# Per-head attention scores and value products: the 128-wide fp32r cases recast as 256-wide matmuls over adjacent high and low halves, with the halves joined on VectorE

A Trainium2 kernel in raw Bass, reviewed for correctness before it was run.

## The reference

~~~python
import jax, jax.numpy as jnp
from jax import lax
import numpy as np
D_MODEL = 2048
BATCH = 1
SEQ = 512
DEPTH = 1
CHUNK = 64
Q_BLOCK = 128
SB_HEADS = 8
SB_HEAD_DIM = 128
SB_WIDTH = SB_HEADS * SB_HEAD_DIM
SA_HEADS = 8
SA_HEAD_DIM = 128
SA_WIDTH = SA_HEADS * SA_HEAD_DIM
IDX_HEADS = 16
IDX_DIM = 64
TOPK_MAX = 256
RMS_EPS = 1e-6
IN_WIDTH = 4 * SB_WIDTH + 4 * SA_WIDTH + IDX_HEADS * IDX_DIM + IDX_DIM + IDX_HEADS + 2 * D_MODEL
kernel_name = "hybrid_stickbreak_dsa_gated_block"
def _split_points():
    sizes = [SB_WIDTH] * 4 + [SA_WIDTH] * 4 + [IDX_HEADS * IDX_DIM, IDX_DIM, IDX_HEADS, D_MODEL, D_MODEL]
    return [int(c) for c in np.cumsum(sizes)[:-1]]
def rms_norm(x, g):
    xf = x.astype(jnp.float32)
    y = xf * lax.rsqrt(jnp.mean(xf * xf, axis=-1, keepdims=True) + RMS_EPS)
    return (y * g.astype(jnp.float32)).astype(x.dtype)
def alibi_slopes(n_heads):
    return jnp.exp2(-8.0 * (jnp.arange(n_heads, dtype=jnp.float32) + 1.0) / n_heads)
def stick_breaking_attention(q, k, v):
    b, s, h, dh = q.shape
    scale = dh ** -0.5
    kpos = jnp.arange(s)
    def block(i):
        start = i * Q_BLOCK
        qb = lax.dynamic_slice_in_dim(q, start, Q_BLOCK, axis=1)
        qpos = start + jnp.arange(Q_BLOCK)
        z = jnp.einsum('bqhd,bshd->bhqs', qb, k).astype(jnp.float32) * scale
        strict = kpos[None, :] < qpos[:, None]
        log_keep = jnp.where(strict, jax.nn.log_sigmoid(-z), 0.0)
        after = lax.cumsum(log_keep, axis=3, reverse=True) - log_keep
        w = jnp.where(strict, jnp.exp(jax.nn.log_sigmoid(z) + after), 0.0)
        return jnp.einsum('bhqs,bshd->bqhd', w.astype(v.dtype), v)
    out = lax.map(block, jnp.arange(s // Q_BLOCK))
    return jnp.moveaxis(out, 0, 1).reshape(b, s, h, dh)
def indexed_sparse_attention(q, k, v, q_idx, k_idx, w_idx):
    b, s, h, dh = q.shape
    n_sel = min(TOPK_MAX, s // 4)
    kpos = jnp.arange(s)
    slopes = alibi_slopes(h)
    def block(i):
        start = i * Q_BLOCK
        qpos = start + jnp.arange(Q_BLOCK)
        visible = kpos[None, :] < (qpos[:, None] // CHUNK + 1) * CHUNK
        qi = lax.dynamic_slice_in_dim(q_idx, start, Q_BLOCK, axis=1)
        wi = lax.dynamic_slice_in_dim(w_idx, start, Q_BLOCK, axis=1).astype(jnp.float32) * IDX_HEADS ** -0.5
        dots = jnp.einsum('bqhd,bsd->bqhs', qi, k_idx).astype(jnp.float32) * IDX_DIM ** -0.5
        score = jnp.einsum('bqhs,bqh->bqs', jax.nn.relu(dots), wi)
        score = jnp.where(visible[None], score, -jnp.inf)
        top_val, top_idx = lax.top_k(score, n_sel)
        valid = jnp.isfinite(top_val)
        kg = jax.vmap(lambda kk, ii: kk[ii])(k, top_idx)
        vg = jax.vmap(lambda vv, ii: vv[ii])(v, top_idx)
        qb = lax.dynamic_slice_in_dim(q, start, Q_BLOCK, axis=1)
        logits = jnp.einsum('bqhd,bqkhd->bhqk', qb, kg).astype(jnp.float32) * dh ** -0.5
        dist = jnp.abs(qpos[None, :, None] - top_idx).astype(jnp.float32)
        logits = logits - slopes[None, :, None, None] * dist[:, None]
        logits = jnp.where(valid[:, None], logits, -jnp.inf)
        p = jax.nn.softmax(logits, axis=-1)
        return jnp.einsum('bhqk,bqkhd->bqhd', p.astype(v.dtype), vg)
    out = lax.map(block, jnp.arange(s // Q_BLOCK))
    return jnp.moveaxis(out, 0, 1).reshape(b, s, h, dh)
def setup_inputs(seed: int = 0) -> dict:
    key = jax.random.key(seed)
    ks = jax.random.split(key, 7)
    x = jax.random.normal(ks[0], (BATCH, SEQ, D_MODEL), jnp.float32)
    norm_gain = 1.0 + 0.01 * jax.random.normal(ks[1], (DEPTH, D_MODEL), jnp.float32)
    w_in = jax.random.normal(ks[2], (DEPTH, D_MODEL, IN_WIDTH), jnp.float32) * D_MODEL ** -0.5
    w_branch_sb = jax.random.normal(ks[3], (DEPTH, SB_WIDTH, D_MODEL), jnp.float32) * SB_WIDTH ** -0.5
    w_branch_sa = jax.random.normal(ks[4], (DEPTH, SA_WIDTH, D_MODEL), jnp.float32) * SA_WIDTH ** -0.5
    w_out = jax.random.normal(ks[5], (DEPTH, D_MODEL, D_MODEL), jnp.float32) * D_MODEL ** -0.5
    final_norm_gain = 1.0 + 0.01 * jax.random.normal(ks[6], (D_MODEL,), jnp.float32)
    return {"x": x, "norm_gain": norm_gain, "w_in": w_in, "w_branch_sb": w_branch_sb,
            "w_branch_sa": w_branch_sa, "w_out": w_out, "final_norm_gain": final_norm_gain}
def reference(x, norm_gain, w_in, w_branch_sb, w_branch_sa, w_out, final_norm_gain):
    b, s, _ = x.shape
    h = x
    splits = _split_points()
    for layer in range(DEPTH):
        u = rms_norm(h, norm_gain[layer])
        proj = jnp.einsum('bsd,de->bse', u, w_in[layer])
        (q_sb, k_sb, v_sb, z_sb, q_sa, k_sa, v_sa, z_sa,
         q_ix, k_ix, w_ix, g_sb, g_sa) = jnp.split(proj, splits, axis=-1)
        o_sb = stick_breaking_attention(q_sb.reshape(b, s, SB_HEADS, SB_HEAD_DIM),
                                        k_sb.reshape(b, s, SB_HEADS, SB_HEAD_DIM),
                                        v_sb.reshape(b, s, SB_HEADS, SB_HEAD_DIM))
        y_sb = jnp.einsum('bse,ed->bsd', o_sb.reshape(b, s, SB_WIDTH) * jax.nn.silu(z_sb), w_branch_sb[layer])
        o_sa = indexed_sparse_attention(q_sa.reshape(b, s, SA_HEADS, SA_HEAD_DIM),
                                        k_sa.reshape(b, s, SA_HEADS, SA_HEAD_DIM),
                                        v_sa.reshape(b, s, SA_HEADS, SA_HEAD_DIM),
                                        q_ix.reshape(b, s, IDX_HEADS, IDX_DIM), k_ix, w_ix)
        y_sa = jnp.einsum('bse,ed->bsd', o_sa.reshape(b, s, SA_WIDTH) * jax.nn.silu(z_sa), w_branch_sa[layer])
        mixed = jax.nn.sigmoid(g_sb) * y_sb + jax.nn.sigmoid(g_sa) * y_sa
        h = h + jnp.einsum('bsd,de->bse', mixed, w_out[layer])
    return rms_norm(h, final_norm_gain)
_drawn_inputs = setup_inputs
def setup_inputs(seed=0):
    import zlib
    import numpy as np
    out = dict(_drawn_inputs(seed))
    spreads = {}
    factors = {'norm_gain': 3.462, 'final_norm_gain': 5.574}
    for name, (base, spread) in spreads.items():
        noise = np.random.default_rng([zlib.crc32(name.encode()), seed]).standard_normal(out[name].shape)
        drawn = base * np.exp(spread * noise) if base else spread * noise
        out[name] = __import__('jax').numpy.asarray(drawn.astype(out[name].dtype))
    for name, factor in factors.items():
        out[name] = (out[name] * factor).astype(out[name].dtype)
    return out
~~~

## The kernel before

This version passed the check below.

Parts that the change does not touch are left out, as marked.

~~~python
from contextlib import ExitStack
import concourse.bass as bass
from concourse import mybir
D_MODEL, SEQ = 2048, 512
HEADS, HD = 8, 128
IDX_HEADS, IDX_DIM = 16, 64
TOPK = min(256, SEQ // 4)
EPS = 1e-6
P = 128
QT = SEQ // P
KT = D_MODEL // P
CW = 512
NS = KT // 2
RING = 4
LEAD = 2
BIG = 1e30
HIDDEN, TAKEN = -3.0e38, -3.4e38
COL_SB = 0
COL_QIX = 8 * HEADS * HD
COL_KIX = COL_QIX + IDX_HEADS * IDX_DIM
KW = IDX_DIM + IDX_HEADS
COL_GATE = COL_KIX + KW
C_QIX, C_SB, C_SA, C_GATE, C_BRANCH, C_OUT, C_END = 0, 2, 10, 18, 26, 30, 34
C_LAST = C_END - 1
SHARED = 3
WK = [SEQ - P * i for i in range(QT)]
OK = [sum(WK[:i]) for i in range(QT)]
WQ = [P * (i + 1) for i in range(QT)]
OQ = [sum(WQ[:i]) for i in range(QT)]
TRI = sum(WK)
SQ = 32
BLOCKS = TRI // P
BK = [OK[i] // P for i in range(QT)]
SMALL = 1024
def build(nc, x, norm_gain, w_in, w_branch_sb, w_branch_sa, w_out, final_gain, out):
    F, R, I = mybir.dt.float32, mybir.dt.float32r, mybir.dt.int32
    ALU, ACT, AX = mybir.AluOpType, mybir.ActivationFunctionType, mybir.AxisListType
    ds = bass.ds
    place = {}
    def at(name, shape, dt, offset):
# ... lines 41 to 46 left out
    TILE = 4 * SEQ
    region("u_hi", KT * TILE)
    region("u_lo", KT * TILE)
    region("area", 32 * TILE)
    region("stage", 2 * 2 * TILE)
    region("w_hi", RING * 2 * TILE)
    region("w_lo", RING * 2 * TILE)
    work = region("work", 11 * TILE + 2 * 4 * TRI)
    region("small", SMALL)
    region("far", 4 * TRI)
    region("const", 4 * 4 * P)
    region("late", 5 * 1024)
    assert top[0] <= nc.sbuf_usable_end, top[0]
    u_hi = at("u_hi", [KT, SEQ], R, place["u_hi"])
    u_lo = at("u_lo", [KT, SEQ], R, place["u_lo"])
    hres = at("hres", [QT, D_MODEL], F, place["u_hi"])
    area = at("area", [32, SEQ], F, place["area"])
    area_r = at("area_r", [32, SEQ], R, place["area"])
    xs = at("xs", [QT, D_MODEL], F, place["area"])
    stage = at("stage", [2, 2, CW], F, place["stage"])
    w_hi = at("w_hi", [RING, 2, CW], R, place["w_hi"])
    w_lo = at("w_lo", [RING, 2, CW], R, place["w_lo"])
    qh, ql, kh, kl, vh, vl = [at(n, [SEQ], R, work + i * TILE)
                              for i, n in enumerate(["qh", "ql", "kh", "kl", "vh", "vl"])]
    x_hi = at("x_hi", [QT, BLOCKS, SQ], R, work + 6 * TILE)
    x_lo = at("x_lo", [QT, BLOCKS, SQ], R, work + 6 * TILE + 4 * TRI)
    x_in = at("x_in", [QT, BLOCKS, SQ], F, work + 6 * TILE + 4 * TRI)
    p_sa = at("p_sa", [QT, SEQ], F, work + 6 * TILE)
    turned = at("turned", [QT, BLOCKS, SQ], F, place["late"])
    w2 = work + 6 * TILE + 8 * TRI
    eb = at("eb", [QT, SEQ], F, w2)
    og = at("og", [SEQ], F, w2 + 4 * TILE)
    ixw = at("ixw", [KT, KW], F, work + 6 * TILE)
    ixw_hi = at("ixw_hi", [KT, KW], R, work + 6 * TILE + 4 * KT * KW)
    ixw_lo = at("ixw_lo", [KT, KW], R, work + 6 * TILE + 8 * KT * KW)
    junk = at("junk", [D_MODEL], F, place["u_lo"] + 12 * TILE)
    gain_rows = at("gain_rows", [P], F, place["late"])
    blank = at("blank", [CW], R, place["late"] + 4 * P)
    rstd_row = at("rstd_row", [SEQ], F, place["late"] + 4 * P + 4 * CW)
    rstd_cols = at("rstd_cols", [QT, P], F, work + 14 * TILE)
    kix_hi = at("kix_hi", [SEQ], R, work)
    kix_lo = at("kix_lo", [SEQ], R, work + TILE)
    kw_t = at("kw_t", [SEQ], F, work + 2 * TILE)
    relu = at("relu", [2, SEQ], F, work + 8 * TILE)
    score = at("score", [2, SEQ], F, work + 10 * TILE)
    dist_i = at("dist_i", [TRI], I, work + 3 * TILE)
    o_first = at("o_first", [4, SEQ], F, w2)
    o_in = at("o_in", [8, SEQ], F, work)
    mix = at("mix", [QT, SEQ], F, work + 8 * TILE)
    mix_sa = at("mix_sa", [SEQ], F, work + 12 * TILE)
    fgain = at("fgain", [D_MODEL], F, place["far"])
    junk2 = at("junk2", [2, CW], F, place["far"] + 4 * D_MODEL)
    assert place["far"] + 4 * D_MODEL + 8 * CW <= top[0]
    hg_last = at("hg_last", [QT, CW], F, work + 12 * TILE)
    last_hi = at("last_hi", [KT - 2 * SHARED, CW], R, place["u_lo"])
    last_lo = at("last_lo", [KT - 2 * SHARED, CW], R, work)
    far = at("far", [TRI], F, place["far"])
    ident = at("ident", [P], F, place["const"])
    hide = at("hide", [P], F, place["const"] + 4 * P)
    neg_one = at("neg_one", [P], F, place["const"] + 8 * P)
    before = at("before", [P], F, place["const"] + 12 * P)
# ... lines 108 to 119 left out
    nmax, psum_p, pinv = [small(n, [QT]) for n in ("nmax", "psum_p", "pinv")]
    slope = small("slope", [HEADS])
    ssq = small("ssq", [QT, 4])
    early = small("early", [QT])
    proj = [nc.alloc_psum_tensor(f"proj{i}", [P, CW], F) for i in range(4)]
    attn = [nc.alloc_psum_tensor(f"attn{i}", [P, CW], F) for i in range(4)]
    kw_bank = attn[3]
    TURN_BANKS = 3
    HEAD_START = 4
    ROW_SLOT = 4
    KEY_SLOTS = {5: (0, 1, 2), 6: (3, 4, 5), 7: (6, 7)}
    def turn_bank(k):
        return attn[k] if k < HEAD_START else attn[(k - HEAD_START) % TURN_BANKS]
    def bank_user(k):
        return k - HEAD_START if k < HEAD_START + TURN_BANKS else k - TURN_BANKS
    def keys_slot(p):
        return [slot for slot, pairs in KEY_SLOTS.items() if p in pairs][0]
    def raw_u(k):
        return by_tile(area[:, 24 + k, :]) if k < KT // 2 else xs[:, :, P * k - D_MODEL // 2:P * k - D_MODEL // 2 + P]
    def by_tile(ap):
        return ap.rearrange("p (i t) -> p i t", i=QT)
    o_dram = nc.dram_tensor("o_scratch", (2 * HEADS, P, SEQ), F, kind="Internal").ap()
# ... lines 142 to 147 left out
    def sem(name):
        return nc.alloc_semaphore(name)
    strip_loaded = [sem("strip_loaded0"), sem("strip_loaded1")]
    strip_hi, strip_lo, strip_used = sem("strip_hi"), sem("strip_lo"), sem("strip_used")
    proj_done, proj_free = sem("proj_done"), sem("proj_free")
    x_loaded = [sem(f"x_loaded{p}") for p in range(NS)]
    gain_loaded, ixw_loaded, consts, masks = sem("gain_loaded"), sem("ixw_loaded"), sem("consts"), sem("masks")
    sumsq, norm_step, rooted = sem("sumsq"), sem("norm_step"), sem("rooted")
    cols_ready, cols_turned, row_ready = sem("cols_ready"), sem("cols_turned"), sem("row_ready")
    first_hi, first_lo = sem("first_hi"), sem("first_lo")
    raw_ready, raw_scaled, un_hi_ready, un_lo_ready = (
        sem("raw_ready"), sem("raw_scaled"), sem("un_hi_ready"), sem("un_lo_ready"))
    gain_turned, gain_ready, blank_ready = sem("gain_turned"), sem("gain_ready"), sem("blank_ready")
    xt_done, u_hi_ready, u_lo_ready = sem("xt_done"), sem("u_hi_ready"), sem("u_lo_ready")
    ixw_hi_ready, ixw_lo_ready, kw_done, kw_scaled = sem("ixw_hi_ready"), sem("ixw_lo_ready"), sem("kw_done"), sem("kw_scaled")
    kix_hi_ready, kix_lo_ready = sem("kix_hi_ready"), sem("kix_lo_ready")
    wix_turned, wix_step, wix_ready, dist_ready, far_ready = sem("wix_turned"), sem("wix_step"), sem("wix_ready"), sem("dist_ready"), sem("far_ready")
    qix_hi_ready = sem("qix_hi_ready")
    dots_done, relu_ready, relu_used, pick_step = sem("dots_done"), sem("relu_ready"), sem("relu_used"), sem("pick_step")
    og_free, qk_hi, qk_lo, v_hi, v_lo = sem("og_free"), sem("qk_hi"), sem("qk_lo"), sem("v_hi"), sem("v_lo")
    z_done, z_masked, e_step, e_ready, sp_ready = sem("z_done"), sem("z_masked"), sem("e_step"), sem("e_ready"), sem("sp_ready")
    hide_ready = sem("hide_ready")
    sp_summed, lw_ready, w_ready = sem("sp_summed"), sem("lw_ready"), sem("w_ready")
    w_low, av_done = sem("w_low"), sem("av_done")
    gate_exp, silu_step, o_ready, o_stored = sem("gate_exp"), sem("silu_step"), sem("o_ready"), sem("o_stored")
    lg_ready, max_ready, p_exp, inv_ready, p_ready = sem("lg_ready"), sem("max_ready"), sem("p_exp"), sem("inv_ready"), sem("p_ready")
    squares_turned, moved, pt_hi = sem("squares_turned"), sem("moved"), sem("pt_hi")
    sigmoid_ready = sem("sigmoid_ready")
    o_loaded = [sem(f"o_loaded{i}") for i in range(4)]
    o_first_hi, o_hi, o_lo = sem("o_first_hi"), sem("o_hi"), sem("o_lo")
    branch_sa_done, attn_free, mix_ready, mix_hi, mix_lo = (
        sem("branch_sa_done"), sem("attn_free"), sem("mix_ready"), sem("mix_hi"), sem("mix_lo"))
    res_loaded, fgain_loaded, h_ready, sq_done, y_stored = (
        sem("res_loaded"), sem("fgain_loaded"), sem("h_ready"), sem("sq_done"), sem("y_stored"))
    y_ready = [sem(f"y_ready{i}") for i in range(4)]
    Y_CUTS = (0, 768, 1280, 1536, D_MODEL)
    def y_part(i, part):
        return hg_last[:, i, :] if part == 3 else hres[:, i, Y_CUTS[part]:Y_CUTS[part + 1]]
    early_step, fin_step = sem("early_step"), sem("fin_step")
    hg_ready, last_done = sem("hg_ready"), sem("last_done")
    SCALE = float(HD) ** -0.5
    HALVES = (slice(0, IDX_DIM), slice(IDX_DIM, P))
    def returned(t):
        return o_first[:, t, :] if t < 4 else o_in[:, (t - 4) % 8, :]
    def bank_done(eng, c, e, strips=NS, done=proj_done, m=None):
        if e < 3:
            eng.wait_ge(done, (c if m is None else m) * 3 + (e + 1))
        else:
            eng.wait_ge(strip_used, c * NS + strips)
    SA_LOOPS = ((0, 4), (4, 6), (6, HEADS))
    V_LOOP = 4
    block = nc.Block()
    with block:
        @block.sync
        def _(sp):
# ... lines 203 to 205 left out
            def load_strip(c, s, src):
                if not (isinstance(c, int) and NS * c + s < 2):
                    sp.wait_ge(strip_lo, c * NS + (s - 1))
                sp.dma_start(stage[:, s % 2, :, :], src).then_inc(strip_loaded[s % 2], 16)
            def load_chunk(c, source, col, moving=False):
                for s in range(NS):
                    load_strip(c, s, source(s)[:, :, ds(col, CW)] if not isinstance(col, int)
                               else source(s)[:, :, col:col + CW])
                    if moving and s == 0:
                        move_squares(c - 1)
            def rows(w):
                return lambda s: w[:, 2 * s:2 * s + 2, :]
            def branch_rows(s):
                return (wsb if s < NS // 2 else wsa)[:, 2 * (s % (NS // 2)):2 * (s % (NS // 2)) + 2, :]
            def first_strip(s):
                load_strip(C_QIX, s, rows(win)(s)[:, :, COL_QIX:COL_QIX + CW])
# ... lines 222 to 235 left out
            def move_squares(c):
                sp.wait_ge(squares_turned, (c + (1 - C_SA)) * QT)
                for a in range(QT):
                    for b in range(QT):
                        sp.dma_start(x_in[SQ * b:SQ * b + SQ, a, :, :], turned[SQ * a:SQ * a + SQ, b, :, :]
                                     ).then_inc(moved, 16)
            with sp.Fori(C_SB, C_SA + 1) as c:
                load_chunk(c, rows(win), c * CW + (COL_SB - C_SB * CW))
            with sp.Fori(C_SA + 1, C_GATE) as c:
                load_chunk(c, rows(win), c * CW + (COL_SB - C_SB * CW), moving=True)
            with sp.Fori(C_GATE, C_BRANCH) as c:
                load_chunk(c, rows(win), c * CW + (COL_GATE - C_GATE * CW), moving=True)
            load_chunk(C_BRANCH, branch_rows, 0, moving=True)
            with sp.Fori(C_BRANCH + 1, C_OUT) as c:
# ... lines 250 to 259 left out
        def _(pool):
# ... lines 261 to 270 left out
            for i in range(QT):
                g.iota(dist_i[:, OQ[i]:OQ[i] + WQ[i]], pattern=[[-1, WQ[i]]], base=P * i,
                       channel_multiplier=1).then_inc(dist_ready, 1)
            pool.nop(nofuse=True).then_inc(og_free, 1)
            def store_head(hh):
                pool.wait_ge(o_ready, hh + 1)
                pool.dma_start(o_dram[ds(hh, 1)].rearrange("a p s -> p (a s)"), og[:, :]).then_inc(o_stored, 16)
                pool.wait_ge(o_stored, hh * 16 + 16)
                pool.nop(nofuse=True).then_inc(og_free, 1)
            with pool.Fori(0, HEADS) as n:
                store_head(n)
# ... lines 282 to 297 left out
        def _(act):
            A = nc.scalar.activation
# ... lines 300 to 378 left out
            def in_second(s):
                def f():
# ... lines 381 to 386 left out
                    if s == 6:
                        act.wait_ge(dist_ready, QT)
                        A(far[:, :], dist_i[:, :], ACT.Abs).then_inc(far_ready, 1)
                        nc.scalar.preload_act_table_set("natural_log_exp_and_others")
                return f
# ... lines 392 to 398 left out
            def relu_step(qi, s):
                def f():
                    for h in (2 * s, 2 * s + 1):
                        n = IDX_HEADS * (qi - 1) + h
                        act.wait_ge(dots_done, n + 1)
                        if n >= 2:
                            act.wait_ge(relu_used, n - 1)
                        A(relu[:, n % 2, 0:WQ[qi]], attn[h % 4][:, 0:WQ[qi]], ACT.Relu).then_inc(relu_ready, 1)
                return f
            for c in range(C_SB, C_SB + 4):
# ... lines 409 to 419 left out
            def stage_qk(hh, q_slot, k_slot):
                def f():
                    act.wait_ge(strip_used, hh * NS + (NS * C_SA - NS + 3))
                    apart()
                    A(qh[:, :], area[:, ds(q_slot, 1), :], ACT.Copy, scale=SCALE).then_inc(qk_hi, 1)
                    A(kh[:, :], area[:, ds(k_slot, 1), :], ACT.Copy).then_inc(qk_hi, 1)
                return f
            def v_high(v_slot):
                A(vh[:, :], area[:, ds(v_slot, 1), :], ACT.Copy).then_inc(v_hi, 1)
            def gate_exp_z(hh, z_slot):
                act.wait_ge(og_free, hh + 1)
                apart()
                A(og[:, :], area[:, ds(z_slot, 1), :], ACT.Exp, scale=-1.0).then_inc(gate_exp, 1)
            def sb_steps(n):
                def e_tile(i):
                    t = eb[:, i, 0:WQ[i]]
                    act.wait_ge(z_masked, n * 4 + i + 1)
                    A(t, attn[i][:, 0:WQ[i]], ACT.Abs).then_inc(e_step, 1)
                    act.wait_ge(e_step, n * 8 + 2 * i + 1)
                    A(t, t, ACT.Exp, scale=-1.0).then_inc(e_step, 1)
# ... lines 440 to 459 left out
            def turned_high(hh):
                act.wait_ge(moved, (hh + 1) * (16 * QT * QT))
                A(x_hi[:, :, :, :], x_in[:, :, :, :], ACT.Copy).then_inc(pt_hi, 1)
            for first, end in SA_LOOPS:
                with act.Fori(first, end) as n:
# ... lines 465 to 513 left out
            def mix_high(c):
                for e in range(4):
                    d = c * 4 + (e - 4 * C_BRANCH)
                    act.wait_ge(mix_ready, d + 1)
                    apart()
                    A(area_r[:, ds(d * 2, 1), :], mix[:, e, :], ACT.Copy).then_inc(mix_hi, 1)
            sig = sigmoid_steps(C_BRANCH)
            chunk(C_BRANCH, [o_high(range(4, 8)), o_high(range(8, 12)), sig[0], o_high(range(12, 16)),
# ... lines 522 to 562 left out
        def _(dve):
            V = nc.vector
# ... lines 565 to 594 left out
            dve.wait_ge(masks, 2)
            V.tensor_scalar(hide[:, :], before[:, :], -1.0, BIG, ALU.add, ALU.mult).then_inc(hide_ready, 1)
            def turned_raw(k):
                dve.wait_ge(xt_done, k + 1)
# ... lines 599 to 636 left out
            def in_first(s):
                def f():
# ... lines 639 to 643 left out
                    if s == 3:
                        dve.wait_ge(sumsq, 2 * QT)
                        V.tensor_tensor(ss[:, :], ssq[:, :, 0], ssq[:, :, 1], ALU.add).then_inc(norm_step, 1)
                        dve.wait_ge(norm_step, 1)
                        rsqrt(slice(0, QT), 1, 1)
# ... lines 649 to 698 left out
            for c in range(C_QIX, C_SB):
                chunk(c, [(in_second if c else in_first)(s) for s in range(NS)])
                for e in range(4):
                    dve.wait_ge(qix_hi_ready, 8 * c + 2 * e + 2)
# ... lines 703 to 707 left out
            def score_step(qi, s):
                w = WQ[qi]
                acc = score[:, qi % 2, 0:w]
                for h in (2 * s, 2 * s + 1):
                    n = IDX_HEADS * (qi - 1) + h
                    dve.wait_ge(relu_ready, n + 1)
                    if h == 0:
                        if n == 0:
                            dve.wait_ge(wix_ready, QT)
                        V.tensor_scalar(acc, relu[:, n % 2, 0:w], wix[:, qi, h:h + 1], None,
                                        ALU.mult).then_inc(relu_used, 1)
                    else:
                        dve.wait_ge(relu_used, n)
                        V.scalar_tensor_tensor(acc, relu[:, n % 2, 0:w], wix[:, qi, h:h + 1], acc,
                                               ALU.mult, ALU.add).then_inc(relu_used, 1)
                if s == NS - 1:
                    dve.wait_ge(relu_used, IDX_HEADS * qi)
                    V.memset(score[0:P // 2, qi % 2, w - P // 2:w], HIDDEN).then_inc(pick_step, 1)
            ROUNDS = TOPK // 8
            PICK = 2 * ROUNDS + 2
            def pick_round(qi, r):
# ... lines 729 to 735 left out
                if r == ROUNDS - 1:
                    dve.wait_ge(pick_step, base + 2)
                    V.tensor_scalar(acc, acc, TAKEN, BIG, ALU.not_equal, ALU.mult).then_inc(pick_step, 1)
                    dve.wait_ge(pick_step, base + 3)
                    t = far[:, OQ[qi]:OQ[qi] + w]
                    V.tensor_tensor(t, t, acc, ALU.add).then_inc(far_ready, 1)
            for c in range(C_SB, C_SB + 4):
                qi = c - C_SB + 1
# ... lines 744 to 750 left out
                    return f
                chunk(c, [step(s) for s in range(NS)])
            with dve.Fori(C_SB + 4, C_SA) as c:
                chunk(c)
            def qk_low(hh, q_slot, k_slot):
                def f():
                    dve.wait_ge(qk_hi, hh * 2 + 2)
                    V.scalar_tensor_tensor(ql[:, :], area[:, ds(q_slot, 1), :], SCALE, qh[:, :].bitcast(F),
                                           ALU.mult, ALU.subtract).then_inc(qk_lo, 1)
                    V.tensor_tensor(kl[:, :], area[:, ds(k_slot, 1), :], kh[:, :].bitcast(F),
                                    ALU.subtract).then_inc(qk_lo, 1)
                return f
            def v_low(hh, v_slot):
                dve.wait_ge(v_hi, hh + 1)
                V.tensor_tensor(vl[:, :], area[:, ds(v_slot, 1), :], vh[:, :].bitcast(F), ALU.subtract).then_inc(v_lo, 1)
            def silu(hh, z_slot):
                dve.wait_ge(gate_exp, hh + 1)
                V.tensor_scalar(og[:, :], og[:, :], 1.0, None, ALU.add).then_inc(silu_step, 1)
                dve.wait_ge(silu_step, hh * 3 + 1)
                V.reciprocal(og[:, :], og[:, :]).then_inc(silu_step, 1)
                dve.wait_ge(silu_step, hh * 3 + 2)
                V.tensor_tensor(og[:, :], og[:, :], area[:, ds(z_slot, 1), :], ALU.mult).then_inc(silu_step, 1)
            def gated(hh):
                dve.wait_ge(av_done, hh + 1)
                dve.wait_ge(silu_step, hh * 3 + 3)
                V.tensor_tensor(og[:, :], attn[0][:, :], og[:, :], ALU.mult).then_inc(o_ready, 1)
            def sb_steps(n):
                def mask_z(i):
                    t = attn[i][:, P * i:P * i + P]
                    dve.wait_ge(z_done, n * 4 + i + 1)
                    V.tensor_tensor(t, t, hide[:, :], ALU.add).then_inc(z_masked, 1)
                def log_weights(i):
                    w = WQ[i]
                    t = p_sa[:, i, 0:w]
                    dve.wait_ge(e_ready, n * 4 + i + 1)
                    V.scalar_tensor_tensor(t, attn[i][:, 0:w], 0.0, eb[:, i, 0:w],
                                           ALU.max, ALU.add).then_inc(sp_ready, 1)
                    dve.wait_ge(sp_ready, n * 4 + i + 1)
                    V.tensor_tensor_scan(t[:, ::-1], t[:, ::-1], t[:, ::-1], 0.0,
                                         ALU.add, ALU.max).then_inc(sp_summed, 1)
                    dve.wait_ge(sp_summed, n * 4 + i + 1)
                    V.tensor_tensor(t, attn[i][:, 0:w], t, ALU.subtract).then_inc(lw_ready, 1)
                def s1():
                    for i in range(QT):
                        mask_z(i)
                    v_low(n, n + 2 * HEADS)
                    log_weights(0)
                    log_weights(1)
                def s4():
                    turn_squares(n, w_ready, n * 4)
                    silu(n, n + 3 * HEADS)
                return [qk_low(n, n, n + HEADS), s1, lambda: log_weights(2), lambda: log_weights(3),
                        s4, lambda: turned_low(n), None, lambda: gated(n)]
            def turn_squares(hh, ready, first):
                dve.wait_ge(ready, first + QT)
                for i in range(QT):
                    V.transpose(turned[:, :, BK[i]:BK[i] + QT - i, :].rearrange("p b i c -> p i b c"),
                                p_sa[:, i:QT, P * i:P * i + P].rearrange("p i (b c) -> p i b c", c=SQ)
                                ).then_inc(squares_turned, 1)
            def turned_low(hh):
                dve.wait_ge(pt_hi, hh + 1)
                V.tensor_tensor(x_lo[:, :, :, :], x_in[:, :, :, :], x_hi[:, :, :, :].bitcast(F),
                                ALU.subtract).then_inc(w_low, 1)
            dve.wait_ge(hide_ready, 1)
            with dve.Fori(0, HEADS) as n:
                chunk(n + C_SA, sb_steps(n))
            def sa_steps(n, slot):
                hh = n + HEADS
                def logits(i):
                    w = WQ[i]
                    t = p_sa[:, i, 0:w]
                    dve.wait_ge(z_done, hh * 4 + i + 1)
                    V.scalar_tensor_tensor(t, far[:, OQ[i]:OQ[i] + w], slope[:, ds(n, 1)], attn[i][:, 0:w],
                                           ALU.mult, ALU.add).then_inc(lg_ready, 1)
                    dve.wait_ge(lg_ready, n * 4 + i + 1)
                    V.tensor_reduce(nmax[:, i:i + 1], t, AX.X, ALU.max, negate=True).then_inc(max_ready, 1)
                def normalize(i):
                    dve.wait_ge(p_exp, n * 4 + i + 1)
                    V.reciprocal(pinv[:, i:i + 1], psum_p[:, i:i + 1]).then_inc(inv_ready, 1)
                    dve.wait_ge(inv_ready, n * 4 + i + 1)
                    t = p_sa[:, i, 0:WQ[i]]
                    V.tensor_scalar(t, t, pinv[:, i:i + 1], None, ALU.mult).then_inc(p_ready, 1)
                def s1():
                    v_low(hh, slot(2))
                    logits(0)
                    logits(1)
                def s2():
                    logits(2)
                    logits(3)
                def s3():
                    normalize(0)
                    normalize(1)
                def s4():
                    normalize(2)
                    normalize(3)
                    turn_squares(hh, p_ready, n * 4)
                    silu(hh, slot(3))
                return [qk_low(hh, slot(0), slot(1)), s1, s2, s3, s4, lambda: turned_low(hh), None,
# ... lines 849 to 861 left out
            def slot_of(c, e, lo):
                if isinstance(c, int):
                    return slice(8 * (c - C_BRANCH) + 2 * e + lo, 8 * (c - C_BRANCH) + 2 * e + lo + 1)
                return ds(c * 8 + (2 * e + lo - 8 * C_BRANCH), 1)
            def mix_sb(c):
                m = c - C_BRANCH
# ... lines 868 to 874 left out
            def mix_both(c):
                m = c - C_BRANCH
                for e in range(4):
                    bank_done(dve, c, e, done=branch_sa_done, m=m)
                    if not (isinstance(c, int) and e == 0):
                        dve.wait_ge(mix_ready, m * 4 + e)
                    V.tensor_tensor(mix_sa[:, :], attn[e][:, :], area[:, slot_of(c, e, 1), :],
                                    ALU.mult).then_inc(attn_free, 1)
                    dve.wait_ge(attn_free, m * 4 + e + 1)
                    if e == 0:
                        dve.wait_ge(proj_free, c * 4 + 4)
                    V.tensor_tensor(mix[:, e, :], mix[:, e, :], mix_sa[:, :], ALU.add).then_inc(mix_ready, 1)
                for e in range(4):
                    dve.wait_ge(mix_hi, m * 4 + e + 1)
# ... lines 889 to 904 left out
            def residual(c, tiles=range(QT), done=bank_done):
                m = c - C_OUT
                sl = slice(CW * m, CW * m + CW)
                for i in tiles:
                    t = hres[:, i, sl]
                    done(dve, c, i)
                    V.tensor_tensor(t, proj[i][:, :], t, ALU.add).then_inc(h_ready, 1)
                for i in tiles:
                    t = hres[:, i, sl]
# ... lines 914 to 931 left out
            for i in range(QT):
                V.tensor_reduce(ss[:, i:i + 1], ssq[:, i, 0:m], AX.X, ALU.add).then_inc(early_step, 1)
            dve.wait_ge(early_step, QT)
            V.tensor_scalar(early[:, :], ss[:, :], 1.0 / D_MODEL, EPS, ALU.mult, ALU.add).then_inc(early_step, 1)
            for i in range(QT):
                t = hres[:, i, CW * m:D_MODEL]
                dve.wait_ge(last_done, i + 1)
                V.tensor_tensor(t, proj[i][:, :], t, ALU.add).then_inc(h_ready, 1)
                dve.wait_ge(h_ready, 4 * m + i + 1)
                V.tensor_tensor(hg_last[:, i, :], t, fgain[:, CW * m:D_MODEL], ALU.mult).then_inc(hg_ready, 1)
# ... lines 942 to 944 left out
                V.scalar_tensor_tensor(v_, ssq[:, i, m:m + 1], 1.0 / D_MODEL, early[:, i:i + 1],
                                       ALU.mult, ALU.add).then_inc(fin_step, 1)
                dve.wait_ge(rooted, i + 2)
                V.reciprocal(y_, r_).then_inc(fin_step, 1)
                dve.wait_ge(fin_step, 5 * i + 2)
                V.tensor_scalar(t_, v_, y_, y_, ALU.mult, ALU.mult).then_inc(fin_step, 1)
                dve.wait_ge(fin_step, 5 * i + 3)
                V.tensor_scalar(t_, t_, -0.5, 1.5, ALU.mult, ALU.add).then_inc(fin_step, 1)
                dve.wait_ge(fin_step, 5 * i + 4)
                V.tensor_tensor(rstd[:, i:i + 1], y_, t_, ALU.mult).then_inc(fin_step, 1)
# ... lines 955 to 960 left out
        def _(pe):
            def mm3(out_, a_hi, a_lo, b_hi, b_lo, start, stop, free=False):
                nc.tensor.matmul(out_, a_hi, b_hi, start=start, stop=False, skip_group_check=free)
                nc.tensor.matmul(out_, a_hi, b_lo, start=False, stop=False, skip_group_check=free)
# ... lines 965 to 1020 left out
            pe.wait_ge(gain_loaded, 16)
            nc.tensor.transpose(kw_bank[:, 0:KT], gain_rows[0:KT, :], ident[0:KT, 0:KT]).then_inc(gain_turned, 1)
            keep_busy(1)
            turn_x(0)
            turn_x(1)
            keep_busy(4)
            def first_strip():
                for j in range(2):
                    pe.wait_ge(u_lo_ready, j + 1)
                    if j == 0:
                        pe.wait_ge(first_lo, 1)
                    else:
                        turn_x(2)
                        turn_x(3)
                        pe.wait_ge(strip_lo, 1)
                    for e in range(4):
                        cols = slice(P * e, P * e + P)
                        m = mm3(proj[e][:, :], w_hi[:, 0, j, cols], w_lo[:, 0, j, cols],
                                u_hi[:, j, :], u_lo[:, j, :], j == 0, False)
                m.then_inc(strip_used, 1)
            def between_strips(s):
# ... lines 1042 to 1044 left out
                if s == ROW_SLOT:
                    pe.wait_ge(cols_ready, QT)
                    for i in range(QT):
                        m = nc.tensor.transpose(kw_bank[:, P * i:P * i + P], rstd_cols[:, i, :], ident[:, :])
                    m.then_inc(cols_turned, 1)
                elif s > ROW_SLOT:
# ... lines 1051 to 1056 left out
            for s in range(1, NS):
                strip(C_QIX, s, False, s == NS - 1, ready=lambda t: pe.wait_ge(u_lo_ready, t + 1))
                between_strips(s)
            def turn_wix():
                pe.wait_ge(kw_scaled, 1)
                pe.wait_ge(raw_ready, KT)
                for i in range(QT):
                    m = nc.tensor.transpose(attn[0][:, KW * i:KW * i + KW], kw_t[0:KW, P * i:P * i + P],
                                            ident[0:KW, 0:KW])
                m.then_inc(wix_turned, 1)
            chunk(C_QIX + 1, [None] * 6 + [turn_wix], ready=lambda t: pe.wait_ge(un_lo_ready, t + 1))
            def dots(qi, s):
                def f():
                    for h in (2 * s, 2 * s + 1):
                        n = IDX_HEADS * (qi - 1) + h
                        if n == 0:
                            pe.wait_ge(kix_lo_ready, 2)
                            pe.wait_ge(wix_ready, QT)
                            pe.wait_ge(proj_free, 4 * C_SB)
                        if n >= 4:
                            pe.wait_ge(relu_ready, n - 3)
                        q = area_r[:, 16 + h, P * qi:P * qi + P]
                        o_ = attn[h % 4][:, 0:WQ[qi]]
                        nc.tensor.matmul(o_, q, kix_lo[:, 0:WQ[qi]], start=True, stop=False)
                        nc.tensor.matmul(o_, q, kix_hi[:, 0:WQ[qi]], start=False, stop=True).then_inc(dots_done, 1)
                return f
            for c in range(C_SB, C_SB + 4):
                qi = c - C_SB + 1
                chunk(c, [dots(qi, s) for s in range(NS)] if qi < QT else ())
            with pe.Fori(C_SB + 4, C_SB + 6) as c:
                chunk(c, tokens="u")
            with pe.Fori(C_SB + 6, C_SA) as c:
                chunk(c)
            def times_v(hh):
                pe.wait_ge(v_lo, hh + 1)
                pe.wait_ge(w_low, hh + 1)
                for i in range(QT):
                    b = slice(BK[i], BK[i] + QT - i)
                    v = slice(P * i, P * i + P)
                    m = mm3(attn[0][:, P * i:SEQ], vh[:, v], vl[:, v],
                            x_hi[:, :, b, :].rearrange("p a i c -> p i a c"),
                            x_lo[:, :, b, :].rearrange("p a i c -> p i a c"), i == 0, i == QT - 1)
                m.then_inc(av_done, 1)
            def scores(hh):
                pe.wait_ge(qk_lo, hh * 2 + 2)
                for i in range(QT):
                    q = slice(P * i, P * i + P)
                    mm3(attn[i][:, 0:WQ[i]], qh[:, q], ql[:, q], kh[:, 0:WQ[i]], kl[:, 0:WQ[i]],
                        True, True).then_inc(z_done, 1)
            def head_steps(hh):
                return [lambda: scores(hh), None, None, None, None, None, lambda: times_v(hh)]
            for first, end in SA_LOOPS:
                with pe.Fori(first, end) as n:
                    chunk(n + C_SA, head_steps(n), tokens="u" if first == V_LOOP else None)
            with pe.Fori(0, 2) as a:
                with pe.Fori(0, 4) as b:
                    n = a * 4 + b
                    chunk(n + C_GATE, head_steps(n + HEADS))
            def branch_chunk(c):
                m_ = c - C_BRANCH
                def sb_free(e):
                    pe.wait_ge(proj_free, c * 4 + (e - 3))
                def sa_free(e):
                    if isinstance(c, int):
                        pe.wait_ge(o_ready, 2 * HEADS)
                    else:
                        pe.wait_ge(attn_free, m_ * 4 + (e - 3))
                ready = (lambda t: pe.wait_ge(o_lo, t + 1)) if isinstance(c, int) else None
                for s in range(NS):
                    h = NS // 2
                    if s < h:
                        strip(c, s, s == 0, s == h - 1, free_of=sb_free, ready=ready)
                    else:
                        strip(c, s, s == h, s == NS - 1, banks=attn, free_of=sa_free, done=branch_sa_done,
                              ready=ready)
            branch_chunk(C_BRANCH)
# ... lines 1133 to 1137 left out
            for s in range(SHARED):
                strip(C_LAST, s, s == 0, False, tokens="mixed",
                      free_of=lambda e: pe.wait_ge(h_ready, 4 * (C_LAST - 1 - C_OUT) + e + 1))
            for i in range(QT):
                for t in range(2 * SHARED, KT):
                    if i == 0 and t % 2 == 0:
                        pe.wait_ge(strip_lo, NS * C_LAST + t // 2 + 1)
                    cols = slice(P * i, P * i + P)
                    m = mm3(proj[i][:, :], area_r[:, 2 * t, cols], area_r[:, 2 * t + 1, cols],
                            last_hi[:, t - 2 * SHARED, :], last_lo[:, t - 2 * SHARED, :], False, t == KT - 1)
                m.then_inc(last_done, 1)
_INS = ["x", "norm_gain", "w_in", "w_branch_sb", "w_branch_sa", "w_out", "final_norm_gain"]
def kernel(**inputs):
    import numpy as np
    import concourse.bacc as bacc
    from concourse.bass_utils import run_bass_kernel_spmd
    nc = bacc.Bacc("TRN2", target_bir_lowering=False, num_devices=1,
                   dynamic_dma_scratch_size=8192)
    arrays, args = {}, []
    for name in _INS:
        a = np.ascontiguousarray(inputs[name])
        arrays[f"in_{name}"] = a
        args.append(nc.dram_tensor(f"in_{name}", a.shape, mybir.dt.from_np(a.dtype), kind="ExternalInput").ap())
    args.append(nc.dram_tensor("out_h", (1, SEQ, D_MODEL), mybir.dt.float32, kind="ExternalOutput").ap())
# ... lines 1162 to 1165 left out
~~~

## The change

Each head has two places where a split-precision product is only 128 columns wide: the scores of query tile 0 and the value product of key tile 3. The change replaces the three narrow fp32r matmuls there with one 128-wide matmul for the low stationary half and one 256-wide matmul. The wide one streams the high and low moving halves together, through the views `k_parts` and `x_parts`. The high-by-low product lands in columns P:2P, and VectorE adds it back through a 128-column scratch called `second`. The value product of tile 3 moves to `attn[1]` and is joined into the last 128 columns of `attn[0]` before gating.

~~~diff
--- before.py
+++ after.py
@@ -70,8 +70,11 @@
                               for i, n in enumerate(["qh", "ql", "kh", "kl", "vh", "vl"])]
     x_hi = at("x_hi", [QT, BLOCKS, SQ], R, work + 6 * TILE)
     x_lo = at("x_lo", [QT, BLOCKS, SQ], R, work + 6 * TILE + 4 * TRI)
     x_in = at("x_in", [QT, BLOCKS, SQ], F, work + 6 * TILE + 4 * TRI)
+    k_parts = at("k_parts", [2, SEQ], R, work + 2 * TILE)
+    second = at("second", [P], F, work + 6 * TILE + 4 * P)
+    x_parts = at("x_parts", [2, QT, BLOCKS, SQ], R, work + 6 * TILE)
     p_sa = at("p_sa", [QT, SEQ], F, work + 6 * TILE)
     turned = at("turned", [QT, BLOCKS, SQ], F, place["late"])
     w2 = work + 6 * TILE + 8 * TRI
     eb = at("eb", [QT, SEQ], F, w2)
@@ -168,8 +171,9 @@
     z_done, z_masked, e_step, e_ready, sp_ready = sem("z_done"), sem("z_masked"), sem("e_step"), sem("e_ready"), sem("sp_ready")
     hide_ready = sem("hide_ready")
     sp_summed, lw_ready, w_ready = sem("sp_summed"), sem("lw_ready"), sem("w_ready")
     w_low, av_done = sem("w_low"), sem("av_done")
+    z_second, av_joined = sem("z_second"), sem("av_joined")
     gate_exp, silu_step, o_ready, o_stored = sem("gate_exp"), sem("silu_step"), sem("o_ready"), sem("o_stored")
     lg_ready, max_ready, p_exp, inv_ready, p_ready = sem("lg_ready"), sem("max_ready"), sem("p_exp"), sem("inv_ready"), sem("p_ready")
     squares_turned, moved, pt_hi = sem("squares_turned"), sem("moved"), sem("pt_hi")
     sigmoid_ready = sem("sigmoid_ready")
@@ -771,15 +775,26 @@
                 dve.wait_ge(silu_step, hh * 3 + 2)
                 V.tensor_tensor(og[:, :], og[:, :], area[:, ds(z_slot, 1), :], ALU.mult).then_inc(silu_step, 1)
             def gated(hh):
                 dve.wait_ge(av_done, hh + 1)
+                V.tensor_reduce(second[:, :], attn[1][:, 0:2 * P].rearrange("p (h c) -> p c h", h=2), AX.X,
+                                ALU.add).then_inc(av_joined, 1)
+                late = attn[0][:, SEQ - P:SEQ]
+                dve.wait_ge(av_joined, hh * 2 + 1)
+                V.tensor_tensor(late, late, second[:, :], ALU.add).then_inc(av_joined, 1)
                 dve.wait_ge(silu_step, hh * 3 + 3)
+                dve.wait_ge(av_joined, hh * 2 + 2)
                 V.tensor_tensor(og[:, :], attn[0][:, :], og[:, :], ALU.mult).then_inc(o_ready, 1)
             def sb_steps(n):
                 def mask_z(i):
                     t = attn[i][:, P * i:P * i + P]
                     dve.wait_ge(z_done, n * 4 + i + 1)
-                    V.tensor_tensor(t, t, hide[:, :], ALU.add).then_inc(z_masked, 1)
+                    if i == 0:
+                        V.tensor_tensor(second[:, :], attn[0][:, P:2 * P], hide[:, :], ALU.add).then_inc(z_second, 1)
+                        dve.wait_ge(z_second, n + 1)
+                        V.tensor_tensor(t, t, second[:, :], ALU.add).then_inc(z_masked, 1)
+                    else:
+                        V.tensor_tensor(t, t, hide[:, :], ALU.add).then_inc(z_masked, 1)
                 def log_weights(i):
                     w = WQ[i]
                     t = p_sa[:, i, 0:w]
                     dve.wait_ge(e_ready, n * 4 + i + 1)
@@ -819,10 +834,16 @@
                 def logits(i):
                     w = WQ[i]
                     t = p_sa[:, i, 0:w]
                     dve.wait_ge(z_done, hh * 4 + i + 1)
-                    V.scalar_tensor_tensor(t, far[:, OQ[i]:OQ[i] + w], slope[:, ds(n, 1)], attn[i][:, 0:w],
-                                           ALU.mult, ALU.add).then_inc(lg_ready, 1)
+                    if i == 0:
+                        V.scalar_tensor_tensor(second[:, :], far[:, OQ[i]:OQ[i] + w], slope[:, ds(n, 1)],
+                                               attn[0][:, P:2 * P], ALU.mult, ALU.add).then_inc(z_second, 1)
+                        dve.wait_ge(z_second, hh + 1)
+                        V.tensor_tensor(t, attn[0][:, 0:P], second[:, :], ALU.add).then_inc(lg_ready, 1)
+                    else:
+                        V.scalar_tensor_tensor(t, far[:, OQ[i]:OQ[i] + w], slope[:, ds(n, 1)], attn[i][:, 0:w],
+                                               ALU.mult, ALU.add).then_inc(lg_ready, 1)
                     dve.wait_ge(lg_ready, n * 4 + i + 1)
                     V.tensor_reduce(nmax[:, i:i + 1], t, AX.X, ALU.max, negate=True).then_inc(max_ready, 1)
                 def normalize(i):
                     dve.wait_ge(p_exp, n * 4 + i + 1)
@@ -1092,15 +1113,25 @@
                 pe.wait_ge(w_low, hh + 1)
                 for i in range(QT):
                     b = slice(BK[i], BK[i] + QT - i)
                     v = slice(P * i, P * i + P)
-                    m = mm3(attn[0][:, P * i:SEQ], vh[:, v], vl[:, v],
+                    if i < QT - 1:
+                        mm3(attn[0][:, P * i:SEQ], vh[:, v], vl[:, v],
                             x_hi[:, :, b, :].rearrange("p a i c -> p i a c"),
-                            x_lo[:, :, b, :].rearrange("p a i c -> p i a c"), i == 0, i == QT - 1)
+                            x_lo[:, :, b, :].rearrange("p a i c -> p i a c"), i == 0, i == QT - 2)
+                    else:
+                        nc.tensor.matmul(attn[1][:, 0:P], vl[:, v], x_hi[:, :, BK[i], :], start=True, stop=False,
+                                         skip_group_check=True)
+                        m = nc.tensor.matmul(attn[1][:, 0:2 * P], vh[:, v], x_parts[:, :, :, BK[i], :],
+                                             start=False, stop=True, skip_group_check=True)
                 m.then_inc(av_done, 1)
             def scores(hh):
                 pe.wait_ge(qk_lo, hh * 2 + 2)
-                for i in range(QT):
+                nc.tensor.matmul(attn[0][:, 0:P], ql[:, 0:P], kh[:, 0:P], start=True, stop=False,
+                                 skip_group_check=True)
+                nc.tensor.matmul(attn[0][:, 0:2 * P], qh[:, 0:P], k_parts[:, :, 0:P], start=False, stop=True,
+                                 skip_group_check=True).then_inc(z_done, 1)
+                for i in range(1, QT):
                     q = slice(P * i, P * i + P)
                     mm3(attn[i][:, 0:WQ[i]], qh[:, q], ql[:, q], kh[:, 0:WQ[i]], kl[:, 0:WQ[i]],
                         True, True).then_inc(z_done, 1)
             def head_steps(hh):
~~~

## The check

The check is the build for the chip, then a run in the instruction-level simulator with its race detector on. The run must end, and the outputs must be finite and agree with the reference within bounds. The ways it can end:

A. it passes
B. a data race: two accesses to the same memory (SBUF, PSUM or DRAM) that nothing orders, a PSUM bank conflict among them
C. a semaphore race: a wait that different increments can meet, or an increment or clear that is not ordered with a wait and can change what the wait sees
D. deadlock or hang: instructions wait on each other for ever, whether the build finds the cycle, the simulator stops, or the run times out
E. NaN or inf turns up in an output or on the way
F. wrong values: finite, but they differ from the reference by more than the check allows
G. a read of memory that was never written or still holds another tile's data, or an access out of bounds
H. the build refuses the kernel: no space, an operand or instruction that the hardware rules do not allow, or a check of the builder such as low-precision accumulation
I. the chip stops the program with an error

## The review, before the run

**Views.** `kh` and `kl` sit at `work + 2*TILE` and `work + 3*TILE`, so `k_parts[:, 0]` and `k_parts[:, 1]` are exactly those two tensors. `x_hi` takes QT·BLOCKS·SQ = 4·10·32 = 1280 = TRI words. `x_lo` starts 4·TRI bytes later, so `x_parts` covers both. BK[3] = 1152/128 = 9, the last of 10 blocks. `x_parts[:, :, :, 9, :]` is 2·4·32 = 256 columns in the (a, c) order the old rearrangement gave. The old moving operand was also 4-D against a 2-D output, so that form is already accepted.

**PSUM bits.** `ql·kh` goes to `attn[0][:, 0:P]` with `start=True`. `qh·[kh, kl]` then goes to 0:2P with `start=False`. Columns P:2P still hold the previous head's value product. The Trainium skill's PSUM page says a starting matmul clears the written-bits of its whole 2 KiB bank in the quadrants it touches. P:2P is therefore overwritten while 0:P accumulates. `attn[1]` in `times_v` works the same way over its old scores. All 128 partitions are written. Both new pairs pass `skip_group_check=True`. The remaining `attn[0]` group starts on all 512 columns at i = 0 and stops at i = 2. The old group also stopped on a sub-range.

**Arithmetic.** All three products of `mm3` remain. SB adds `hide` once, through `second`. SA adds the distance term and the low product into `second`, then adds `attn[0][:, 0:P]`. Each DVE instruction has one PSUM tensor input. The reduction reads [P, 128, 2] along X into [P, 128], in fp32.

**`second`.** It occupies bytes 512..1023 of the `p_sa` / `x_hi` region. Within `p_sa` that is `p_sa[:, 0, 128:256]`. Tile 0 uses only 0:128, and `turn_squares` reads row 0 only for i = 0, columns 0:128. No live `p_sa` value is hit, and `x_in` starts at byte 5120.
- Against `x_hi`, `gated` writes `second` only after `dve.wait_ge(av_done, hh + 1)`, which the last PE reader of `x_parts` increments.
- The next head's `mask_z` or `logits` follows that on the same engine. `turned_high` writes `x_hi` only after `moved`, which follows `squares_turned` and so the earlier readers of `second`.
- `ixw`, an earlier tenant, belongs to the first chunks.

**`attn[1]` reuse.** `times_v` waits on `w_low`. That lies behind `log_weights` or `logits`, ACT's exponentials, the transposes, `moved` and `pt_hi`, so every reader of the scores has finished. After the join, the next `scores` waits on `qk_lo`, issued by DVE after `gated`. The branch chunk waits on `o_ready` at 2·HEADS. `av_done` is on the last matmul, after all `attn[0]` matmuls on in-order PE.

**Counts.** `z_done` is still 4 per head: one wide matmul plus three `mm3`. `z_second` rises by 1 per head; SB waits n+1 and SA waits hh+1, ending at 16. `av_joined` rises by 2 per head against waits 2hh+1 and 2hh+2, ending at 32. DVE alone increments both. Each same-engine read of `second`, and the joined `late` columns, is behind a wait. The visible semaphores total about 110.

**Least trusted.** `o_in[6]` starts at `work + 6*TILE`, so the reload of head outputs overlaps `second`. Those loads are not shown. If they were released by `av_done` at 16, the last `gated` would race them. If they follow `store_head(15)`, its `pool.wait_ge(o_ready, hh + 1)` puts them after the join. The latter is likelier, because Pool issues the stores in order and the outputs return through `o_scratch`. A lesser doubt is that fp32r operands are read through views whose writers use other names. The kernel already aliases memory by address throughout, so this is probably harmless.

A 80%, B 7%, C 1%, D 1%, E 1%, F 4%, G 2%, H 4%, I 0%.

Forecast: A.

## The result

The version read memory that it had not written, or went out of bounds.

~~~text
RuntimeError: Attempt to read data for sbuf tensor k_parts_67 (id: 24) accessed memory that's potentially conflicting with
  - kh_60 (line 41, 
~~~

## The repair

A later version passed the same check. Against the failing version:

~~~diff
--- before.py
+++ after.py
@@ -60,26 +60,25 @@
     u_hi = at("u_hi", [KT, SEQ], R, place["u_hi"])
     u_lo = at("u_lo", [KT, SEQ], R, place["u_lo"])
     hres = at("hres", [QT, D_MODEL], F, place["u_hi"])
     area = at("area", [32, SEQ], F, place["area"])
     area_r = at("area_r", [32, SEQ], R, place["area"])
     xs = at("xs", [QT, D_MODEL], F, place["area"])
     stage = at("stage", [2, 2, CW], F, place["stage"])
     w_hi = at("w_hi", [RING, 2, CW], R, place["w_hi"])
     w_lo = at("w_lo", [RING, 2, CW], R, place["w_lo"])
-    qh, ql, kh, kl, vh, vl = [at(n, [SEQ], R, work + i * TILE)
-                              for i, n in enumerate(["qh", "ql", "kh", "kl", "vh", "vl"])]
-    x_hi = at("x_hi", [QT, BLOCKS, SQ], R, work + 6 * TILE)
-    x_lo = at("x_lo", [QT, BLOCKS, SQ], R, work + 6 * TILE + 4 * TRI)
+    qh, ql, vh, vl = [at(n, [SEQ], R, work + i * TILE) for i, n in ((0, "qh"), (1, "ql"), (4, "vh"), (5, "vl"))]
+    k_parts = at("k_parts", [2, SEQ], R, work + 2 * TILE)
+    kh, kl = k_parts[:, 0, :], k_parts[:, 1, :]
+    x_parts = at("x_parts", [2, QT, BLOCKS, SQ], R, work + 6 * TILE)
+    x_hi, x_lo = x_parts[:, 0, :, :, :], x_parts[:, 1, :, :, :]
+    second = at("second", [P], F, work + 6 * TILE + 4 * P)
     x_in = at("x_in", [QT, BLOCKS, SQ], F, work + 6 * TILE + 4 * TRI)
-    k_parts = at("k_parts", [2, SEQ], R, work + 2 * TILE)
-    second = at("second", [P], F, work + 6 * TILE + 4 * P)
-    x_parts = at("x_parts", [2, QT, BLOCKS, SQ], R, work + 6 * TILE)
     p_sa = at("p_sa", [QT, SEQ], F, work + 6 * TILE)
     turned = at("turned", [QT, BLOCKS, SQ], F, place["late"])
     w2 = work + 6 * TILE + 8 * TRI
     eb = at("eb", [QT, SEQ], F, w2)
     og = at("og", [SEQ], F, w2 + 4 * TILE)
     ixw = at("ixw", [KT, KW], F, work + 6 * TILE)
     ixw_hi = at("ixw_hi", [KT, KW], R, work + 6 * TILE + 4 * KT * KW)
     ixw_lo = at("ixw_lo", [KT, KW], R, work + 6 * TILE + 8 * KT * KW)
     junk = at("junk", [D_MODEL], F, place["u_lo"] + 12 * TILE)
~~~

## Why

**The fault.** The change adds second names over bytes that already have owners:

`k_parts = at("k_parts", [2, SEQ], R, work + 2 * TILE)`
`x_parts = at("x_parts", [2, QT, BLOCKS, SQ], R, work + 6 * TILE)`

`kh` and `kl` stay separate tensors at `work + 2 * TILE` and `work + 3 * TILE`, and their printed writers still use those names. ScalarE writes `kh[:, :]` in `stage_qk`, and VectorE writes `kl[:, :]` in `qk_low`. Nothing printed ever writes through `k_parts`.

**Order of events, head 0, from the code.**
1. ScalarE writes `qh` and `kh`, and VectorE waits on `qk_hi` and writes `ql` and `kl`.
2. PE enters `scores(0)` and passes `pe.wait_ge(qk_lo, hh * 2 + 2)`. All four tensors have been written by then.
3. The first matmul reads `ql` and `kh` under the names that wrote them.
4. The second matmul streams `k_parts[:, :, 0:P]`. With TILE = 4·512 = 2048 bytes, half 0 is the first 128 words of `kh` and half 1 the first 128 words of `kl`.

The simulator refuses most reads of bytes that still belong to an earlier tile. It names the reader, `k_parts_67`, and the owner, `kh_60`. The "line 41" in the message falls in the part of `at` that is left out, so it appears to be the place where the tensor is made. The message is cut after that.

The bytes were therefore not empty. They held the intended values under another tensor's ownership, which is the second half of case G.

**A second instance.** `times_v` reads `x_parts[:, :, :, BK[i], :]`, while `turned_high` writes `x_hi` and `turned_low` writes `x_lo`. That is the same pattern, and it comes later: `scores` is step 0 of the chunk and `times_v` is step 6. No run shows it failing, because the first error ended the run.

**The repair.** Two pairs of lines remove the cause:

`k_parts = at("k_parts", [2, SEQ], R, work + 2 * TILE)` with `kh, kl = k_parts[:, 0, :], k_parts[:, 1, :]`
`x_parts = at("x_parts", [2, QT, BLOCKS, SQ], R, work + 6 * TILE)` with `x_hi, x_lo = x_parts[:, 0, :, :, :], x_parts[:, 1, :, :, :]`

Each pair of halves is now one tensor and its halves are slices of it, so writer and reader share an owner. The offsets match the old ones: `kl` is 2048 bytes after `kh`, and `x_lo` is 4·4·10·32 = 5120 = 4·TRI bytes after `x_hi`. No instruction, wait or address is altered in the printed diff.

By that arithmetic the stored data was already right, and the repair brings the declared ownership into line with it. It does not disable the check, which now covers the joined tensors.

Rewriting the list comprehension for `qh, ql, vh, vl` only drops the two names that moved. `second` is redeclared earlier at the same offset, which has no evident part in the cure. `x_in` keeps its own name over the `x_lo` half. It is written by the DMA and read as `x_in` before `x_lo` overwrites it, so each read follows a write under its own name.

**Not settled.** The evidence does not show whether the cut message also listed `kl`. No run shows repairing `k_parts` alone, so whether `x_parts` would then have been refused rests on the like pattern. The passing later version shows that the shared scratch `second` and the new PSUM scheme hold under this check.

## On a chip

Probably only the checker objects: the Trainium skill's SBUF page describes an operand as a start address with steps and counts, with no tensor name in it. By the offsets, `k_parts` and `x_parts` address exactly the bytes of their halves, behind the same semaphore waits as in the repaired version. No run on a chip is shown.

## The review in hindsight

The review came upon the cause and set it aside: "A lesser doubt is that fp32r operands are read through views whose writers use other names. The kernel already aliases memory by address throughout, so this is probably harmless." G got 2%.

The first half of that was the fault. The second assumed that the existing aliases read across names, and this was not checked. Where writer and reader are both printed, they take turns: `x_in` is filled by the DMA and read as `x_in`, then `x_lo` is written and read as `x_lo` at the same address. `mix_high` writes `area_r`, and the last chunk's matmuls read `area_r`.

Where a printed step reads such values in another dtype, the code writes `qh[:, :].bitcast(F)`, `kh[:, :].bitcast(F)` or `x_hi[:, :, :, :].bitcast(F)`, which keeps the owner. Looking for any writer of `k_parts` would have found none, against a simulator that refuses bytes belonging to an earlier tile.

The "Views" paragraph showed that the addresses coincide, which settles where the values lie but not the ownership. The doubt given first place, the reload into `o_in`, was not what failed.

## What to carry to other kernels

When a change adds a tensor name over bytes that another name already owns, list the last writer of each new read and check that it wrote through the same tensor. Equal addresses and correct ordering do not satisfy a simulator that tracks ownership. Address reuse in which each name writes before it reads passed here; writing under one name and reading under another did not. To read two adjacent buffers as one operand, allocate the joint tensor and make the parts slices of it.
